# A change to a kernel

A Trainium2 kernel in Tile. Each change is traced through the code before it is run; then its result is given, and at the end why.

## The inputs

From the reference program:

~~~python
D_MODEL = 1024
BATCH = 1
SEQ = 2048
DEPTH = 1
EXPAND = 2
D_INNER = EXPAND * D_MODEL
D_SB = D_INNER // 2
D_SSD = D_INNER - D_SB
SB_HEAD_DIM = 64
SB_HEADS = D_SB // SB_HEAD_DIM
SB_BLOCK = 128
SSD_HEAD_DIM = 64
SSD_HEADS = D_SSD // SSD_HEAD_DIM
SSD_GROUPS = 2
SSD_STATE = 128
SSD_CHUNK = 128
CONV_W = 4
CONV_DIM = D_SSD + 2 * SSD_GROUPS * SSD_STATE
D_IN_PROJ = 4 * D_SB + D_SSD + CONV_DIM + SSD_HEADS
EPS = 1e-6
kernel_name = "hymba_stickbreaking_ssd_layer"
_drawn_inputs = setup_inputs
def setup_inputs(seed: int = 0) -> dict:
    key = jax.random.key(seed)
    ks = jax.random.split(key, 14)
    f32 = jnp.float32
    x = jax.random.normal(ks[0], (BATCH, SEQ, D_MODEL), f32)
    norm_w = 1.0 + 0.02 * jax.random.normal(ks[1], (DEPTH, D_MODEL), f32)
    w_in = jax.random.normal(ks[2], (DEPTH, D_MODEL, D_IN_PROJ), f32) * D_MODEL ** -0.5
    q_norm_w = 1.0 + 0.02 * jax.random.normal(ks[3], (DEPTH, SB_HEAD_DIM), f32)
    k_norm_w = 1.0 + 0.02 * jax.random.normal(ks[4], (DEPTH, SB_HEAD_DIM), f32)
    conv_w = jax.random.normal(ks[5], (DEPTH, CONV_W, CONV_DIM), f32) * CONV_W ** -0.5
    conv_b = 0.01 * jax.random.normal(ks[6], (DEPTH, CONV_DIM), f32)
    u = jax.random.uniform(ks[7], (DEPTH, SSD_HEADS), f32)
    dt0 = jnp.exp(u * (math.log(0.1) - math.log(0.001)) + math.log(0.001))
    dt_bias = dt0 + jnp.log(-jnp.expm1(-dt0))
    A_log = jnp.log(jax.random.uniform(ks[8], (DEPTH, SSD_HEADS), f32, minval=1.0, maxval=16.0))
    D_skip = 1.0 + 0.02 * jax.random.normal(ks[9], (DEPTH, SSD_HEADS), f32)
    sb_norm_w = 1.0 + 0.02 * jax.random.normal(ks[10], (DEPTH, D_SB), f32)
    ssd_norm_w = 1.0 + 0.02 * jax.random.normal(ks[11], (DEPTH, D_SSD), f32)
    w_out = jax.random.normal(ks[12], (DEPTH, D_INNER, D_MODEL), f32) * D_INNER ** -0.5
    return {"x": x, "norm_w": norm_w, "w_in": w_in, "q_norm_w": q_norm_w,
            "k_norm_w": k_norm_w, "conv_w": conv_w, "conv_b": conv_b,
            "dt_bias": dt_bias, "A_log": A_log, "D_skip": D_skip,
            "sb_norm_w": sb_norm_w, "ssd_norm_w": ssd_norm_w, "w_out": w_out}
def setup_inputs(seed=0):
    import zlib
    import numpy as np
    out = dict(_drawn_inputs(seed))
    spreads = {}
    factors = {'q_norm_w': 8.0,
     'k_norm_w': 8.0,
     'conv_b': 7.279,
     'D_skip': 7.032,
     'sb_norm_w': 5.843,
     'ssd_norm_w': 5.686}
    for name, (base, spread) in spreads.items():
        noise = np.random.default_rng([zlib.crc32(name.encode()), seed]).standard_normal(out[name].shape)
        drawn = base * np.exp(spread * noise) if base else spread * noise
        out[name] = __import__('jax').numpy.asarray(drawn.astype(out[name].dtype))
    for name, factor in factors.items():
        out[name] = (out[name] * factor).astype(out[name].dtype)
    return out
~~~

## The kernel

This version passes the check below.

~~~python
from contextlib import ExitStack
import concourse.bass as bass
import concourse.tile as tile
from concourse import mybir
from concourse.masks import make_identity
from concourse._compat import with_exitstack
F32 = mybir.dt.float32
F32R = mybir.dt.float32r
BF16 = mybir.dt.bfloat16
I32 = mybir.dt.int32
AF = mybir.ActivationFunctionType
ALU = mybir.AluOpType
AX = mybir.AxisListType
PSUM = bass.MemoryType.PSUM
P = 128
DM = 1024
KT = DM // P
SEQ = 2048
HALF = 1024
NP = 8
EPS = 1e-6
NEG = -1.0e30
V_NW, V_QW, V_KW, V_CW, V_CB, V_D, V_SBW, V_SSW, V_AL, V_DTB, V_N = 0, 8, 9, 10, 58, 70, 78, 86, 94, 110, 111
SG_BC, SG_X0, SG_X1, SG_Z0, SG_Z1, SG_PAIR = 0, 1, 2, 3, 4, 5
def f32(t):
    return t.bitcast(F32)
@with_exitstack
def hybrid_layer_kernel(ctx: ExitStack, tc: tile.TileContext, x, wA, wdt, vec, w_out, out):
    nc = tc.nc
    te, ve, sc, gp = nc.tensor, nc.vector, nc.scalar, nc.gpsimd
    ysb_d = nc.dram_tensor("ysb_scr", [NP, P, SEQ], F32).ap()
    yss_d = nc.dram_tensor("yss_scr", [NP, P, SEQ], F32).ap()
    kc_d = nc.dram_tensor("kc_scr", [2 * NP, 2, P, 512], F32).ap()
    vc_d = nc.dram_tensor("vc_scr", [2 * NP, 2, P, 4, P], F32).ap()
    acs_d = nc.dram_tensor("acs_scr", [2, P, P], F32).ap()
    psum = ctx.enter_context(tc.tile_pool(name="psum", bufs=1, space=PSUM))
    const = ctx.enter_context(tc.tile_pool(name="const", bufs=1))
    def ps(tag):
        return psum.tile([P, 512], F32, name=tag, bufs={"z": 3, "t": 2, "av": 1, "pj": 2}[tag])
    vt = const.tile([P, V_N], F32, name="vt")
    nc.sync.dma_start(vt, vec)
    ident = const.tile([P, P], F32, name="ident")
    make_identity(nc, ident)
    identb = const.tile([P, P], BF16, name="identb")
    ve.tensor_copy(identb, ident)
    ones = const.tile([P, P], F32, name="ones")
    ve.memset(ones, 1.0)
    tri = const.tile([P, P], F32, name="tri")
    gp.affine_select(tri, ones, [[1, P]], ALU.is_ge, 0.0, base=0, channel_multiplier=-1)
    maskf = const.tile([P, P], F32, name="maskf")
    ve.memset(maskf, NEG)
    gp.affine_select(maskf, maskf, [[1, P]], ALU.is_ge, 0.0, base=0, channel_multiplier=-1)
    maskb = const.tile([P, P], BF16, name="maskb")
    ve.tensor_copy(maskb, maskf)
    zero1 = const.tile([P, 1], F32, name="zero1")
    ve.memset(zero1, 0.0)
    hist = const.tile([P, 12, 3], F32, name="hist")
    ve.memset(hist, 0.0)
    carry = const.tile([P, 16, 64], F32, name="carry")
    ve.memset(carry, 0.0)
    wdr = const.tile([P, KT, 16], F32, name="wdr")
    nc.sync.dma_start(wdr, wdt)
    wdh = const.tile([P, KT, 16], F32R, name="wdh")
    ve.tensor_copy(wdh, wdr)
    wdl = const.tile([P, KT, 16], F32R, name="wdl")
    ve.tensor_sub(wdl, wdr, f32(wdh))
    a_bc = const.tile([P, 16], F32, name="a_bc")
    a_t = const.tile([P, 16], F32, name="a_t")
    sc.activation(a_t, vt[:, V_AL:V_AL + 16], AF.Sigmoid, scale=-1.0)
    sc.activation(a_bc, vt[:, V_AL:V_AL + 16], AF.Sigmoid)
    ve.reciprocal(a_t, a_t)
    ve.scalar_tensor_tensor(a_bc, a_bc, -1.0, a_t, ALU.mult, ALU.mult)
    def rsqrt(pool, ss, n, inv, tag):
        xv = pool.tile([P, n], F32, name=tag + "x")
        y = pool.tile([P, n], F32, name=tag + "y")
        t = pool.tile([P, n], F32, name=tag + "t")
        ve.tensor_scalar(xv, ss, inv, EPS, ALU.mult, ALU.add)
        ve.tensor_scalar(y.bitcast(I32), xv.bitcast(I32), -0.5, 1597463007.0, ALU.mult, ALU.add)
        for _ in range(3):
            ve.scalar_tensor_tensor(t, xv, -0.5, y, ALU.mult, ALU.mult)
            ve.tensor_mul(t, t, y)
            ve.scalar_tensor_tensor(y, t, 1.5, y, ALU.add, ALU.mult)
        return y
    def main_part():
        with ExitStack() as mctx:
            hp = mctx.enter_context(tc.tile_pool(name="hp", bufs=1))
            wp = mctx.enter_context(tc.tile_pool(name="wp", bufs=1))
            for H in range(2):
                half(H, hp, wp)
    def load_w(wp, sg):
        wh, wl = [], []
        for kt in range(KT):
            raw = wp.tile([P, 512], F32, name="wraw", bufs=3)
            nc.sync.dma_start(raw, wA[sg, kt])
            h = wp.tile([P, 512], F32R, name="wh", bufs=8)
            sc.copy(h, raw)
            l = wp.tile([P, 512], F32R, name="wl", bufs=8)
            gp.tensor_sub(l, raw, f32(h))
            wh.append(h)
            wl.append(l)
        return wh, wl
    def half(H, hp, wp):
        hh = [[hp.tile([P, 512], F32R, name=f"hh{k}_{q}") for q in range(2)] for k in range(KT)]
        hl = [[hp.tile([P, 512], F32R, name=f"hl{k}_{q}") for q in range(2)] for k in range(KT)]
        with tc.tile_pool(name="xp", bufs=2) as xp:
            for q in range(2):
                t0 = H * HALF + q * 512
                xt = xp.tile([P, 4, DM], F32, name="xt")
                ss = xp.tile([P, 4], F32, name="ss")
                for t in range(4):
                    nc.sync.dma_start(xt[:, t, :], x[t0 + t * P:t0 + (t + 1) * P, :])
                    junk = xp.tile([P, DM], F32, name="junk")
                    sc.activation(junk, xt[:, t, :], AF.Square, accum_out=ss[:, t:t + 1])
                r = rsqrt(xp, ss, 4, 1.0 / DM, "nx")
                for t in range(4):
                    ve.tensor_scalar_mul(xt[:, t, :], xt[:, t, :], r[:, t:t + 1])
                for kt in range(KT):
                    tp = ps("t")
                    for t in range(4):
                        te.transpose(tp[:, t * P:(t + 1) * P], xt[:, t, kt * P:(kt + 1) * P], ident)
                    w = vt[:, V_NW + kt:V_NW + kt + 1]
                    sc.activation(hh[kt][q], tp, AF.Copy, scale=w)
                    ve.scalar_tensor_tensor(hl[kt][q], tp, w, f32(hh[kt][q]), ALU.mult, ALU.subtract)
        def proj_t(wts, cs, q, m=P):
            pj = ps("pj")
            wh, wl = wts
            for kt in range(KT):
                a, b = wh[kt][:, cs], wl[kt][:, cs]
                te.matmul(pj[:m], a, hh[kt][q], start=(kt == 0), stop=False)
                te.matmul(pj[:m], a, hl[kt][q], start=False, stop=False)
                te.matmul(pj[:m], b, hh[kt][q], start=False, stop=(kt == KT - 1))
            return pj
        ssd(H, wp, proj_t)
        attention(H, wp, hh, hl, proj_t)
    def ssd(H, wp, proj_t):
        with tc.tile_pool(name="sp", bufs=1) as sp:
            def small(name):
                return sp.tile([P, P], F32, name=name)
            xdt = small("xdt")
            for q in range(2):
                pj = proj_t(([wdh[:, k, :] for k in range(KT)], [wdl[:, k, :] for k in range(KT)]),
                            slice(0, 16), q, m=16)
                dtT = sp.tile([16, 512], F32, name="dtT")
                sc.activation(dtT, pj[:16], AF.Identity, bias=vt[0:16, V_DTB:V_DTB + 1])
                tp = ps("t")
                for i in range(4):
                    te.transpose(tp[:, i * 16:(i + 1) * 16], dtT[:, i * P:(i + 1) * P], ident[:16, :16])
                ve.tensor_copy(xdt[:, q * 64:(q + 1) * 64], tp[:, 0:64])
            s = small("s_")
            t = small("t_")
            sc.activation(t, xdt, AF.Abs)
            sc.activation(s, t, AF.Sigmoid, scale=-1.0)
            ve.tensor_scalar(t, s, -1.0, 2.0, ALU.mult, ALU.add)
            ve.reciprocal(t, t)
            ve.tensor_mul(s, s, t)
            ve.tensor_mul(t, s, s)
            pl = small("pl")
            ve.tensor_scalar_mul(pl, t, 1.0 / 17.0)
            for d in (15.0, 13.0, 11.0, 9.0, 7.0, 5.0, 3.0):
                ve.scalar_tensor_tensor(pl, pl, 1.0 / d, t, ALU.add, ALU.mult)
            ve.scalar_tensor_tensor(pl, pl, 1.0, s, ALU.add, ALU.mult)
            ve.tensor_scalar(t, xdt, 0.0, 0.5, ALU.max, ALU.mult)
            ve.tensor_add(pl, pl, t)
            dt = small("dt")
            ve.tensor_scalar_mul(dt, pl, 2.0)
            dA = small("dA")
            ve.tensor_tensor(dA.rearrange("p (c h) -> p c h", h=16), dt.rearrange("p (c h) -> p c h", h=16),
                             a_bc.unsqueeze(1).broadcast_to([P, 8, 16]), op=ALU.mult)
            p1 = ps("t")
            te.matmul(p1[:, :P], tri, dA, start=True, stop=True)
            acs = small("acs")
            sc.copy(acs, p1[:, :P])
            p2 = ps("t")
            te.matmul(p2[:, :P], ones, dA, start=True, stop=True)
            te.transpose(p2[:, P:2 * P], acs, ident)
            acT = small("acT")
            sc.copy(acT, p2[:, P:2 * P])
            nc.sync.dma_start(acs_d[H], acT)
            dec = small("dec")
            dte = small("dte")
            ve.tensor_sub(dte, p2[:, :P], acs)
            XT = [sp.tile([P, HALF], F32, name=f"XT{g}") for g in range(12)]
            for sg in (SG_BC, SG_X0, SG_X1):
                wts = load_w(wp, sg)
                for gi in range(4):
                    g = 8 + gi if sg == SG_BC else (sg - SG_X0) * 4 + gi
                    cw = [vt[:, V_CW + g * 4 + i:V_CW + g * 4 + i + 1] for i in range(4)]
                    cb_ = vt[:, V_CB + g:V_CB + g + 1]
                    for q in range(2):
                        pj = proj_t(wts, slice(gi * P, (gi + 1) * P), q)
                        u = sp.tile([P, 515], F32, name="u", bufs=2)
                        gp.tensor_copy(u[:, 0:3], hist[:, g, :])
                        sc.copy(u[:, 3:515], pj)
                        gp.tensor_copy(hist[:, g, :], u[:, 512:515])
                        xc = sp.tile([P, 512], F32, name="xc", bufs=2)
                        sc.activation(xc, u[:, 0:512], AF.Identity, scale=cw[0], bias=cb_)
                        ve.scalar_tensor_tensor(xc, u[:, 1:513], cw[1], xc, ALU.mult, ALU.add)
                        ve.scalar_tensor_tensor(xc, u[:, 2:514], cw[2], xc, ALU.mult, ALU.add)
                        ve.scalar_tensor_tensor(xc, u[:, 3:515], cw[3], xc, ALU.mult, ALU.add)
                        sg_ = sp.tile([P, 512], F32, name="sg", bufs=2)
                        sc.activation(sg_, xc, AF.Sigmoid)
                        gp.tensor_mul(XT[g][:, q * 512:(q + 1) * 512], xc, sg_)
            sc.activation(dec, p2[:, :P], AF.Exp)
            sc.activation(dte, dte, AF.Exp)
            for c in range(8):
                csl = slice(c * P, (c + 1) * P)
                xd = sp.tile([P, 16, 64], F32, name="xd")
                xdd = sp.tile([P, 16, 64], F32, name="xdd")
                for b in range(2):
                    tp = ps("t")
                    for j in range(4):
                        te.transpose(tp[:, j * P:(j + 1) * P], XT[b * 4 + j][:, csl], ident)
                    hs = slice(c * 16 + b * 8, c * 16 + b * 8 + 8)
                    ve.tensor_tensor(xd[:, b * 8:(b + 1) * 8, :], tp.rearrange("p (h d) -> p h d", d=64),
                                     dt[:, hs].unsqueeze(2).broadcast_to([P, 8, 64]), op=ALU.mult)
                    gp.tensor_tensor(xdd[:, b * 8:(b + 1) * 8, :], xd[:, b * 8:(b + 1) * 8, :],
                                     dte[:, hs].unsqueeze(2).broadcast_to([P, 8, 64]), op=ALU.mult)
                tp = ps("t")
                for g in range(2):
                    te.transpose(tp[:, g * P:(g + 1) * P], XT[8 + g][:, csl], ident)
                    te.matmul(tp[:, (2 + g) * P:(3 + g) * P], XT[8 + g][:, csl], XT[10 + g][:, csl],
                              start=True, stop=True)
                bn = sp.tile([P, 2, P], F32, name="bn", bufs=2)
                sc.copy(bn, tp[:, 0:256].rearrange("p (g n) -> p g n", g=2))
                cb = sp.tile([P, 2, P], F32, name="cb", bufs=2)
                ve.tensor_tensor(cb, tp[:, 256:512].rearrange("p (g n) -> p g n", g=2),
                                 tri.unsqueeze(1).broadcast_to([P, 2, P]), op=ALU.mult)
                ea = sp.tile([P, 8, P], F32, name="ea", bufs=1)
                for par in range(2):
                    src = acs_d[H, c * 16 + par, :]
                    nc.sync.dma_start(ea[par * 64:(par + 1) * 64], bass.AP(
                        tensor=src.tensor, offset=src.offset, ap=[[0, 64], [2 * P, 8], [1, P]]))
                for b in range(2):
                    sc.activation(ea[:, b * 4:(b + 1) * 4, :], ea[:, b * 4:(b + 1) * 4, :], AF.Exp)
                for g in range(2):
                    yd = ps("z")
                    yo = ps("z")
                    for hq in range(2):
                        h0 = g * 8 + hq * 4
                        lm = sp.tile([P, 4, P], F32, name="lm", bufs=3)
                        src = acs_d[H, c * 16 + h0, :]
                        nc.sync.dma_start(lm, bass.AP(tensor=src.tensor, offset=src.offset,
                                                      ap=[[0, P], [P, 4], [1, P]]))
                        for i in range(4):
                            ve.tensor_scalar(lm[:, i, :], lm[:, i, :], acs[:, c * 16 + h0 + i:c * 16 + h0 + i + 1],
                                             0.0, ALU.subtract, ALU.min)
                        sc.activation(lm, lm, AF.Exp)
                        gp.tensor_tensor(lm, lm, cb[:, g, :].unsqueeze(1).broadcast_to([P, 4, P]), op=ALU.mult)
                        for i in range(4):
                            h = h0 + i
                            r0 = (i % 2) * 64
                            j = (h0 + i) // 2 - g * 4
                            te.matmul(yd[r0:r0 + 64, j * P:(j + 1) * P], xd[:, h, :], lm[:, i, :],
                                      start=True, stop=True)
                    for j in range(4):
                        h = g * 8 + 2 * j
                        te.matmul(yo[:, j * P:(j + 1) * P], carry[:, h:h + 2, :], XT[10 + g][:, csl],
                                  start=True, stop=True)
                    eg = ea[:, g * 4:(g + 1) * 4, :]
                    ve.tensor_tensor(eg, yo.rearrange("p (j t) -> p j t", t=P), eg, op=ALU.mult)
                    ve.tensor_tensor(eg, yd.rearrange("p (j t) -> p j t", t=P), eg, op=ALU.add)
                    for j in range(4):
                        xg = XT[g * 4 + j][:, csl]
                        ve.scalar_tensor_tensor(xg, xg, vt[:, V_D + g * 4 + j:V_D + g * 4 + j + 1], eg[:, j, :],
                                                ALU.mult, ALU.add)
                    st = ps("av")
                    te.matmul(st, bn[:, g, :], xdd[:, g * 8:(g + 1) * 8, :], start=True, stop=True)
                    cg = carry[:, g * 8:(g + 1) * 8, :]
                    ve.tensor_tensor(cg, cg, dec[:, c * 16 + g * 8:c * 16 + g * 8 + 8].unsqueeze(2)
                                     .broadcast_to([P, 8, 64]), op=ALU.mult)
                    ve.tensor_tensor(cg, st.rearrange("p (h d) -> p h d", d=64), cg, op=ALU.add)
            for sg in (SG_Z0, SG_Z1):
                wts = load_w(wp, sg)
                for gi in range(4):
                    j = (sg - SG_Z0) * 4 + gi
                    for q in range(2):
                        pj = proj_t(wts, slice(gi * P, (gi + 1) * P), q)
                        gz = sp.tile([P, 512], F32, name="sg", bufs=2)
                        sc.activation(gz, pj, AF.Sigmoid)
                        ve.tensor_mul(gz, pj, gz)
                        yv = XT[j][:, q * 512:(q + 1) * 512]
                        gp.tensor_mul(yv, yv, gz)
                        nc.sync.dma_start(yss_d[j, :, H * HALF + q * 512:H * HALF + (q + 1) * 512], yv)
    def attention(H, wp, hh, hl, proj_t):
        with tc.tile_pool(name="ap", bufs=1) as ap_:
            for p in range(NP):
                wts = load_w(wp, SG_PAIR + p)
                wh, wl = wts
                qs, ms, vs, gs = [], [], [], []
                for q in range(2):
                    V = ap_.tile([P, 4, 2, P], F32R, name="V", bufs=3)
                    raw = ap_.tile([P, 4, 256], F32, name="raw", bufs=2)
                    ss = ap_.tile([P, 4, 4], F32, name="ss", bufs=2)
                    for t in range(4):
                        tsl = slice(t * P, (t + 1) * P)
                        pj = ps("pj")
                        for kt in range(KT):
                            a, b = hh[kt][q][:, tsl], hl[kt][q][:, tsl]
                            te.matmul(pj[:, :384], a, wh[kt][:, 0:384], start=(kt == 0), stop=False)
                            te.matmul(pj[:, :384], a, wl[kt][:, 0:384], start=False, stop=False)
                            te.matmul(pj[:, :384], b, wh[kt][:, 0:384], start=False, stop=(kt == KT - 1))
                        sq = ap_.tile([P, 4, 64], F32, name="sq", bufs=1)
                        sc.activation(sq, pj[:, :256].rearrange("p (g d) -> p g d", d=64), AF.Square)
                        sc.copy(raw[:, t, :], pj[:, :256])
                        ve.reduce_sum(ss[:, t, :], sq, axis=AX.X)
                        vflat = V[:, t].rearrange("p e c -> p (e c)")
                        vhi = bass.AP(tensor=vflat.tensor, offset=vflat.offset, ap=[vflat.ap[0], [192, 2], [1, 64]])
                        vlo = vflat[:, 64:192].rearrange("p (e d) -> p e d", d=64)
                        vin = pj[:, 256:384].rearrange("p (e d) -> p e d", d=64)
                        sc.copy(vhi, vin)
                        ve.tensor_tensor(vlo, vin, f32(vhi), op=ALU.subtract)
                    r = rsqrt(ap_, ss.rearrange("p t g -> p (t g)"), 16, 1.0 / 64, "qk")
                    rv = raw.rearrange("p t (g d) -> p (t g) d", d=64)
                    ve.tensor_tensor(rv, rv, r.unsqueeze(2).broadcast_to([P, 16, 64]), op=ALU.mult)
                    AB = [ap_.tile([P, 2, 512], F32R, name="AB", bufs=3) for _ in range(2)]
                    M = [ap_.tile([P, 512], F32R, name="M", bufs=5) for _ in range(2)]
                    for qk in range(2):
                        tp = ps("t")
                        for t in range(4):
                            te.transpose(tp[:, t * P:(t + 1) * P], raw[:, t, qk * P:(qk + 1) * P], ident)
                        dst = [a[:, 0, :] for a in AB] if qk == 0 else M
                        for e in range(2):
                            own = slice(e * 64, e * 64 + 64)
                            oth = slice(64 - e * 64, 128 - e * 64)
                            w = vt[own, V_QW + qk:V_QW + qk + 1]
                            sc.activation(dst[e][own], tp[own], AF.Copy, scale=w)
                            ve.scalar_tensor_tensor(dst[e][oth], tp[own], w, f32(dst[e][own]), ALU.mult, ALU.subtract)
                    for e in range(2):
                        for a0, b0 in ((0, 64), (64, 0)):
                            nc.sync.dma_start(f32(AB[e][a0:a0 + 64, 1, :]), f32(AB[e][b0:b0 + 64, 0, :]))
                    if H == 0:
                        for e in range(2):
                            nc.sync.dma_start(kc_d[2 * p + e, q], f32(M[e]))
                            nc.sync.dma_start(vc_d[2 * p + e, q], f32(V[:, :, e, :]))
                    pj = proj_t(wts, slice(384, 512), q)
                    gz = ap_.tile([P, 512], F32, name="gz", bufs=2)
                    sc.activation(gz, pj, AF.Sigmoid)
                    ve.tensor_mul(gz, pj, gz)
                    qs.append(AB)
                    ms.append(M)
                    vs.append(V)
                    gs.append(gz)
                for q in range(2):
                    Q = 2 * H + q
                    y = ap_.tile([P, 512], F32, name="y", bufs=2)
                    for e in range(2):
                        head(H, ap_, p, e, q, Q, qs[q][e], ms, vs, gs[q], y)
                    nc.sync.dma_start(ysb_d[p, :, Q * 512:(Q + 1) * 512], y)
    def head(H, ap_, p, e, q, Q, AB, ms, vs, gz, y):
        av = ps("av")
        prev = [None] * 4
        for c in range(Q, -1, -1):
            cq = c - 2 * H
            if cq >= 0:
                M, V = ms[cq][e], vs[cq][:, :, e, :]
            else:
                M = ap_.tile([P, 512], F32R, name="Mc", bufs=2)
                nc.sync.dma_start(f32(M), kc_d[2 * p + e, c])
                V = ap_.tile([P, 4, P], F32R, name="Vc", bufs=2)
                nc.sync.dma_start(f32(V), vc_d[2 * p + e, c])
            diag = c == Q
            ws = []
            for i in range(4):
                nk = (i + 1) * P if diag else 512
                isl = slice(i * P, (i + 1) * P)
                zp = ps("z")
                te.matmul(zp[:, :nk], AB[:, 0, isl], M[:, :nk], start=True, stop=False)
                te.matmul(zp[:, :nk], AB[:, 1, isl], M[:, :nk], start=False, stop=not diag)
                if diag:
                    te.matmul(zp[:, isl], identb, maskb, start=False, stop=True)
                w = ap_.tile([P, 512], F32, name="w", bufs=6)
                sc.activation(w[:, :nk], zp[:, :nk], AF.Sigmoid, scale=0.125)
                sc.activation(zp[:, :nk], zp[:, :nk], AF.Sigmoid, scale=-0.125)
                pp = ap_.tile([P, 513], F32, name="pp", bufs=6)
                if diag:
                    gp.memset(pp[:, nk:nk + 1], 1.0)
                    init = 1.0
                else:
                    gp.tensor_copy(pp[:, nk:nk + 1], prev[i][:, 0:1])
                    init = prev[i][:, 0:1]
                ve.tensor_tensor_scan(pp[:, 0:nk][:, ::-1], zp[:, 0:nk][:, ::-1],
                                      zero1[:, 0:1].broadcast_to([P, nk]), init, ALU.mult, ALU.add)
                gp.tensor_mul(w[:, :nk], w[:, :nk], pp[:, 1:nk + 1])
                prev[i] = pp
                ws.append(w)
            for j in range(4):
                lo = j if diag else 0
                tp = ps("t")
                for i in range(lo, 4):
                    te.transpose(tp[:, i * P:(i + 1) * P], ws[i][:, j * P:(j + 1) * P], ident)
                rs = slice(lo * P, 512)
                th = ap_.tile([P, 512], F32R, name="th", bufs=2)
                sc.copy(th[:, rs], tp[:, rs])
                tl = ap_.tile([P, 512], F32R, name="tl", bufs=2)
                ve.tensor_tensor(tl[:, rs], tp[:, rs], f32(th[:, rs]), op=ALU.subtract)
                te.matmul(av[:, rs], V[:, j, :], th[:, rs], start=(diag and j == 0), stop=False)
                te.matmul(av[:, rs], V[:, j, :], tl[:, rs], start=False, stop=(c == 0 and j == 3))
        own = slice(e * 64, e * 64 + 64)
        oth = slice(64 - e * 64, 128 - e * 64)
        sc.copy(y[own], av[oth])
        ve.tensor_tensor(y[own], av[own], y[own], op=ALU.add)
        gp.tensor_mul(y[own], y[own], gz[own])
    def out_part():
        with tc.tile_pool(name="op", bufs=1) as op:
            wh, wl = {}, {}
            for kt in range(16):
                raw = op.tile([P, DM], F32, name="woraw", bufs=2)
                nc.sync.dma_start(raw, w_out[kt * P:(kt + 1) * P, :])
                wh[kt] = op.tile([P, DM], F32R, name=f"woh{kt}")
                wl[kt] = op.tile([P, DM], F32R, name=f"wol{kt}")
                sc.copy(wh[kt], raw)
                ve.tensor_sub(wl[kt], raw, f32(wh[kt]))
            for t in range(SEQ // P):
                tsl = slice(t * P, (t + 1) * P)
                res = op.tile([P, DM], F32, name="res", bufs=2)
                nc.sync.dma_start(res, x[tsl, :])
                for br, (src, off) in enumerate(((ysb_d, V_SBW), (yss_d, V_SSW))):
                    yr = op.tile([P, 8, P], F32, name="yr", bufs=2)
                    nc.sync.dma_start(yr, src[:, :, tsl].rearrange("k p t -> p k t"))
                    sq = op.tile([P, 8, P], F32, name="sq", bufs=1)
                    sc.activation(sq, yr, AF.Square)
                    sqs = op.tile([P, P], F32, name="sqs", bufs=2)
                    ve.reduce_sum(sqs, sq.rearrange("p k t -> p t k"), axis=AX.X)
                    mp = ps("t")
                    te.matmul(mp[:, 0:2], sqs, ones[:, 0:2], start=True, stop=True)
                    ms_ = op.tile([P, 1], F32, name="ms", bufs=2)
                    ve.tensor_copy(ms_, mp[:, 0:1])
                    r = rsqrt(op, ms_, 1, 1.0 / DM, "ro")
                    yh = op.tile([P, 8, P], F32R, name="yh", bufs=2)
                    yl = op.tile([P, 8, P], F32R, name="yl", bufs=2)
                    gp.tensor_tensor(yr, yr, vt[:, off:off + 8].unsqueeze(2).broadcast_to([P, 8, P]), op=ALU.mult)
                    sc.copy(yh, yr)
                    ve.tensor_sub(yl, yr, f32(yh))
                    for ch in range(2):
                        cs = slice(ch * 512, (ch + 1) * 512)
                        acc = ps("z")
                        for k in range(8):
                            kt = br * 8 + k
                            te.matmul(acc, yh[:, k, :], wh[kt][:, cs], start=(k == 0), stop=False)
                            te.matmul(acc, yh[:, k, :], wl[kt][:, cs], start=False, stop=False)
                            te.matmul(acc, yl[:, k, :], wh[kt][:, cs], start=False, stop=(k == 7))
                        ve.scalar_tensor_tensor(res[:, cs], acc, r[:, 0:1], res[:, cs], ALU.mult, ALU.add)
                nc.sync.dma_start(out[tsl, :], res)
    main_part()
    out_part()
def _layout(inp):
    import numpy as np
    w_in = inp["w_in"][0]
    kp = w_in.reshape(KT, P, w_in.shape[1])
    groups = [np.r_[6144:6656], np.r_[5120:5632], np.r_[5632:6144], np.r_[4096:4608], np.r_[4608:5120]]
    for p in range(NP):
        c = np.arange(p * P, (p + 1) * P)
        groups.append(np.concatenate([c, 1024 + c, 2048 + c, 3072 + c]))
    wA = np.ascontiguousarray(np.stack([kp[:, :, g] for g in groups]))
    wdt = np.ascontiguousarray(kp[:, :, 6656:6672].transpose(1, 0, 2))
    vec = np.zeros((P, V_N), w_in.dtype)
    vec[:, V_NW:V_NW + 8] = inp["norm_w"][0].reshape(8, P).T
    vec[:, V_QW] = np.tile(inp["q_norm_w"][0], 2)
    vec[:, V_KW] = np.tile(inp["k_norm_w"][0], 2)
    vec[:, V_CW:V_CW + 48] = inp["conv_w"][0].reshape(4, 12, P).transpose(2, 1, 0).reshape(P, 48)
    vec[:, V_CB:V_CB + 12] = inp["conv_b"][0].reshape(12, P).T
    vec[:, V_D:V_D + 8] = np.repeat(inp["D_skip"][0], 64).reshape(8, P).T
    vec[:, V_SBW:V_SBW + 8] = inp["sb_norm_w"][0].reshape(8, P).T
    vec[:, V_SSW:V_SSW + 8] = inp["ssd_norm_w"][0].reshape(8, P).T
    vec[:, V_AL:V_AL + 16] = np.tile(inp["A_log"][0], (P, 1))
    vec[:16, V_DTB] = inp["dt_bias"][0]
    return {"x": inp["x"][0], "wA": wA, "wdt": wdt, "vec": vec, "w_out": inp["w_out"][0]}
def kernel(**inputs):
    import numpy as _np
    import concourse.bacc as _bacc
    import concourse.tile as _tile
    from concourse import mybir as _mybir
    from concourse.bass_utils import run_bass_kernel_spmd as _run
    nc = _bacc.Bacc("TRN2", target_bir_lowering=False, num_devices=1)
    arrays, args = {}, []
    for name, a in _layout({k: _np.asarray(v) for k, v in inputs.items()}).items():
        a = _np.ascontiguousarray(a)
        arrays[f"in_{name}_dram"] = a
        args.append(nc.dram_tensor(f"in_{name}_dram", a.shape, _mybir.dt.from_np(a.dtype), kind="ExternalInput").ap())
    args.append(nc.dram_tensor("out_0_dram", (SEQ, DM), F32, kind="ExternalOutput").ap())
    with _tile.TileContext(nc) as tc:
        hybrid_layer_kernel(tc, *args)
    r = _run(nc, [arrays], core_ids=[0])
    return r.results[0]["out_0_dram"].reshape(1, SEQ, DM)
~~~

## The check

Each version is built for the chip and then run in the instruction-level simulator with its race detector on. The run must end, and the outputs must be finite and agree with the reference within bounds. A version can fail by a data race, a semaphore race, a deadlock, NaN or inf, wrong values, a read of memory that it has not written, or a refusal by the build. The simulator fills memory that was never written with NaN and refuses most reads of bytes that still belong to an earlier tile. Tile gives a tile its slot at its first write; tiles of one tag take their slots in the order in which the code first writes them, while other ready work may be reordered; a deadlock over slots is found when the kernel is built.

## Change 1, to the kernel above

~~~diff
--- before.py
+++ after.py
@@ -32,6 +32,7 @@
     yss_d = nc.dram_tensor("yss_scr", [NP, P, SEQ], F32).ap()
     kc_d = nc.dram_tensor("kc_scr", [2 * NP, 2, P, 512], F32).ap()
     vc_d = nc.dram_tensor("vc_scr", [2 * NP, 2, P, 4, P], F32).ap()
+    vb_d = nc.dram_tensor("vb_scr", [NP, P], F32).ap()
     acs_d = nc.dram_tensor("acs_scr", [2, P, P], F32).ap()
     psum = ctx.enter_context(tc.tile_pool(name="psum", bufs=1, space=PSUM))
     const = ctx.enter_context(tc.tile_pool(name="const", bufs=1))
@@ -52,8 +53,6 @@
     gp.affine_select(maskf, maskf, [[1, P]], ALU.is_ge, 0.0, base=0, channel_multiplier=-1)
     maskb = const.tile([P, P], BF16, name="maskb")
     ve.tensor_copy(maskb, maskf)
-    zero1 = const.tile([P, 1], F32, name="zero1")
-    ve.memset(zero1, 0.0)
     hist = const.tile([P, 12, 3], F32, name="hist")
     ve.memset(hist, 0.0)
     carry = const.tile([P, 16, 64], F32, name="carry")
@@ -93,7 +92,7 @@
             raw = wp.tile([P, 512], F32, name="wraw", bufs=3)
             nc.sync.dma_start(raw, wA[sg, kt])
             h = wp.tile([P, 512], F32R, name="wh", bufs=8)
-            sc.copy(h, raw)
+            gp.tensor_scalar(h, raw, 1.0, 0.0, ALU.mult, ALU.add)
             l = wp.tile([P, 512], F32R, name="wl", bufs=8)
             gp.tensor_sub(l, raw, f32(h))
             wh.append(h)
@@ -289,6 +288,7 @@
                 qs, ms, vs, gs = [], [], [], []
                 for q in range(2):
                     V = ap_.tile([P, 4, 2, P], F32R, name="V", bufs=3)
+                    vr = ap_.tile([P, 4, P], F32, name="vr", bufs=2)
                     raw = ap_.tile([P, 4, 256], F32, name="raw", bufs=2)
                     ss = ap_.tile([P, 4, 4], F32, name="ss", bufs=2)
                     for t in range(4):
@@ -303,12 +303,28 @@
                         sc.activation(sq, pj[:, :256].rearrange("p (g d) -> p g d", d=64), AF.Square)
                         sc.copy(raw[:, t, :], pj[:, :256])
                         ve.reduce_sum(ss[:, t, :], sq, axis=AX.X)
-                        vflat = V[:, t].rearrange("p e c -> p (e c)")
-                        vhi = bass.AP(tensor=vflat.tensor, offset=vflat.offset, ap=[vflat.ap[0], [192, 2], [1, 64]])
-                        vlo = vflat[:, 64:192].rearrange("p (e d) -> p e d", d=64)
-                        vin = pj[:, 256:384].rearrange("p (e d) -> p e d", d=64)
-                        sc.copy(vhi, vin)
-                        ve.tensor_tensor(vlo, vin, f32(vhi), op=ALU.subtract)
+                        sc.copy(vr[:, t, :], pj[:, 256:384])
+                    vs_ = ap_.tile([P, 4, P], F32, name="vs", bufs=1)
+                    if H == 0 and q == 0:
+                        gp.memset(vs_[0:1, 0, :], 0.0)
+                    elif q == 0:
+                        nc.sync.dma_start(vs_[0:1, 0, :], vb_d[p:p + 1, :])
+                    else:
+                        nc.sync.dma_start(vs_[0:1, 0, :], vprev[P - 1:P, 3, :])
+                    nc.sync.dma_start(vs_[0:1, 1:4, :], vr[P - 1:P, 0:3, :])
+                    nc.sync.dma_start(vs_[1:P], vr[0:P - 1])
+                    if H == 0 and q == 1:
+                        nc.sync.dma_start(vb_d[p:p + 1, :], vr[P - 1:P, 3, :])
+                    vprev = vr
+                    gp.tensor_sub(vs_, vr, vs_)
+                    vflat = V.rearrange("p t e c -> p (t e c)")
+                    vhi = bass.AP(tensor=vflat.tensor, offset=vflat.offset,
+                                  ap=[vflat.ap[0], [256, 4], [192, 2], [1, 64]])
+                    vlo = bass.AP(tensor=vflat.tensor, offset=vflat.offset + 64,
+                                  ap=[vflat.ap[0], [256, 4], [64, 2], [1, 64]])
+                    vin = vs_.rearrange("p t (e d) -> p t e d", d=64)
+                    gp.tensor_scalar(vhi, vin, 1.0, 0.0, ALU.mult, ALU.add)
+                    gp.tensor_tensor(vlo, vin, f32(vhi), op=ALU.subtract)
                     r = rsqrt(ap_, ss.rearrange("p t g -> p (t g)"), 16, 1.0 / 64, "qk")
                     rv = raw.rearrange("p t (g d) -> p (t g) d", d=64)
                     ve.tensor_tensor(rv, rv, r.unsqueeze(2).broadcast_to([P, 16, 64]), op=ALU.mult)
@@ -368,20 +384,13 @@
                 te.matmul(zp[:, :nk], AB[:, 1, isl], M[:, :nk], start=False, stop=not diag)
                 if diag:
                     te.matmul(zp[:, isl], identb, maskb, start=False, stop=True)
-                w = ap_.tile([P, 512], F32, name="w", bufs=6)
-                sc.activation(w[:, :nk], zp[:, :nk], AF.Sigmoid, scale=0.125)
+                be = ap_.tile([P, 512], F32, name="be", bufs=3)
+                sc.activation(be[:, :nk], zp[:, :nk], AF.Sigmoid, scale=0.125)
                 sc.activation(zp[:, :nk], zp[:, :nk], AF.Sigmoid, scale=-0.125)
-                pp = ap_.tile([P, 513], F32, name="pp", bufs=6)
-                if diag:
-                    gp.memset(pp[:, nk:nk + 1], 1.0)
-                    init = 1.0
-                else:
-                    gp.tensor_copy(pp[:, nk:nk + 1], prev[i][:, 0:1])
-                    init = prev[i][:, 0:1]
-                ve.tensor_tensor_scan(pp[:, 0:nk][:, ::-1], zp[:, 0:nk][:, ::-1],
-                                      zero1[:, 0:1].broadcast_to([P, nk]), init, ALU.mult, ALU.add)
-                gp.tensor_mul(w[:, :nk], w[:, :nk], pp[:, 1:nk + 1])
-                prev[i] = pp
+                w = ap_.tile([P, 512], F32, name="w", bufs=8)
+                ve.tensor_tensor_scan(w[:, 0:nk][:, ::-1], zp[:, 0:nk][:, ::-1], be[:, 0:nk][:, ::-1],
+                                      0.0 if diag else prev[i][:, 0:1], ALU.mult, ALU.add)
+                prev[i] = w
                 ws.append(w)
             for j in range(4):
                 lo = j if diag else 0
~~~

### Trace

1. The diff, hunk by hunk.
 - DRAM scratch `vb_d` [8, 128] is added.
 - Constant `zero1` goes.
 - In `load_w` the high part `h` moves from `sc.copy` to `gp.tensor_scalar(h, raw, 1.0, 0.0, ...)`, tags `wraw` and `wh`.
 - In `attention`, tile `vr` [P,4,128] (2 slots) is new, and V is no longer filled inside the t loop.
 - After that loop `vs_` (tag `vs`, 1 slot) takes `vr` moved down one token through DMAs, then `vr - vs_`, and `vhi`/`vlo` of V are written by GpSimd.
 - In `head`, tag `pp` goes, `be` (3 slots) comes, `w` grows from 6 to 8 slots. The scan takes `be` as its second stream, writes `w`, and starts at 0.0 or `prev[i][:, 0:1]`.

2. Is the algebra the same? The old code had b_j = sigmoid(z), P_j the suffix product of (1 - b), and weight b_j * P_{j+1} = P_{j+1} - P_j. The new state is S_j = (1 - b_j) S_{j+1} + b_j, so S_j = 1 - P_j and the weight is S_j - S_{j+1}. Summing (S_j - S_{j+1}) v_j with S = 0 past the last key gives the sum of S_j (v_j - v_{j-1}) with v_{-1} = 0. The weights sent to the matmul are S and V holds differences, so the identity holds if the shift and the seeds are right.

3. Seeds and mask. On the diagonal, `maskf` keeps -1e30 where k >= p. There `be` is 0 and the rewritten `zp` is 1, so S stays at the 0.0 seed until the first allowed key. Row 0 ends all zero. Columns beyond nk = (i+1)*128 would also have S = 0, so skipping blocks i < j drops only zeros. For c < Q the seed is `prev[i][:, 0:1]`, column 0 of the later chunk's `w`, which the reversed scan writes last. That is S of the next key.

4. The shift. Token t*128+p sits at [p, t]. `vs_[1:P]` takes `vr[0:P-1]`, that is [127,4,128] on both sides. `vs_[0:1, 1:4]` takes `vr[127, 0:3]`. The corner [0, 0] has three cases:
 - H=0, q=0: zero by memset.
 - q=1: `vprev[P - 1:P, 3, :]`, where `vprev` is the q=0 `vr` of the same pair, still in the other of two slots.
 - H=1, q=0: `vb_d[p:p+1]`, stored at H=0, q=1 from token 1023.

 All of `vs_` is covered before `gp.tensor_sub(vs_, vr, vs_)`, and `vprev` is bound at q=0 before q=1 uses it. The DRAM round trip has a tracked store before its load, a whole half earlier in program order. The Trainium skill's DMA page says the same queue orders nothing; only the completion semaphore does, and Tile emits that wait on the overlap of `vb_d`, `vr` and `vs_` accesses.

5. V layout. Per t the row is 256 wide: head 0 is [hi, lo], head 1 is [lo, hi]. `vhi` steps [256,4],[192,2],[1,64], covering 0..63 and 192..255. `vlo` starts at 64 with [256,4],[64,2],[1,64], covering 64..191. Together they fill 4*256 elements, all within one partition. `vin` is [P,4,2,64], so shapes agree with three free dimensions, and the vector page names three 3-D patterns for such an instruction. The cached `vc_d` store follows in code and receives differences, consistent with H=1. In `head`, `own` and `oth` still pick hi and lo sums.

6. Are the operands legal? `gp.tensor_scalar` reads `raw` or `vs_` and writes F32R, all in SBUF; PSUM is touched only by `sc.copy(vr[:, t, :], pj[:, 256:384])` on ScalarE. GpSimd already writes F32R through `gp.tensor_sub(l, ...)`. The subtraction that forms the low part reads the stored `h`, so hi + lo equals the source however the high part rounds. The scan has one PSUM tensor (`zp`) and one SBUF tensor (`be`), both starting at partition 0. The PSUM page allows at most one tensor from PSUM and does not count pointer scalars. `zero1` has no reader left: its only use was the replaced scan.

7. In-place access. `be` is read from `zp` before the second sigmoid overwrites `zp` on the same engine; the scan follows. `gp.tensor_sub` on identical positions touches each partition only from its own core, so no other core's partitions are read.

8. Unwritten bytes. On the diagonal `w` is written to nk columns. Transposes use `ws[i]` for i >= j, at most column (j+1)*128 <= nk. `prev[i]` reads column 0. Nothing beyond is read.

9. Slots. For Q = 3, c=3 takes w slots 0..3, c=2 takes 4..7 while reading 0..3 as seeds, and c=1 reuses 0..3 after the scans of c=2 and the transposes of c=3, both earlier in code. `be` returns after its scan. `vs_` at q=1 awaits `vlo` of q=0, which needs a V slot. Pair p uses V slots 0 and 1, pair p+1 uses slot 2 and then one of those two, freed by heads of p that do not need p+1. `vr` releases `pj` without any V slot. In `load_w`, `h` waits for readers of the previous group, as `l` on GpSimd does. No cycle appears.

10. Space in bytes per partition during attention.
 - Constants: 448+512+256+512+512+512+256+160+4096+1536+128 = 8928.
 - `hp`: 32*2048 = 65536. `wp`: 19*2048 = 38912.
 - `ap`: V 12288, vr 4096, raw 8192, ss 128, sq 1024, vs 2048, rsqrt 192, AB 12288, M 10240, gz 4096, y 4096, Mc 4096, Vc 4096, be 6144, w 16384, th 4096, tl 4096 = 97600.

 The total is 210976. The SBUF page gives 224 - 16 = 208 KiB, 212992, as roughly usable. That leaves 2016 bytes, tight but within.

11. Precision. The weights are now near 1 rather than sparse, so up to 2048 differences telescope in fp32. Query and key weights scaled by 8 make z steep, so S is mostly 0 or 1. Rounding is near 1e-7 a term, some 1e-6 to 1e-5 over a row, against values near 1. `th` + `tl` and hi + lo keep the splits near full fp32. A mismatch between the two sigmoids shifts S only by that relative error.

12. Weighing. No ordering, shape or value fault was found. The remaining doubts are the 2016 byte margin and the added rounding. The riskiest new access is the chunk-boundary read of `vb_d` and `vprev`; `nc.sync.dma_start(vb_d[p:p+1, :], vr[P - 1:P, 3, :])` under H == 0 and q == 1 closes it. The forecast is a pass.

Verdict before the run: it passes the check (chance of passing: 83 in 100).

### Result

The version passed the check.

## Why change 1 passed

A near version was refused by the build:

~~~text
ValueError: Not enough space for pool "ap" with 97.3125 kb per partition, max_allocated=0 in MemoryType.SB. There was 97.125 kb per partition left
  Pool allocated at kernel.py:284
  line 491, in kernel: hybrid_layer_kernel(tc, *args)
~~~

From that version to this one:

~~~diff
--- before.py
+++ after.py
@@ -385,5 +385,5 @@
                 if diag:
                     te.matmul(zp[:, isl], identb, maskb, start=False, stop=True)
-                be = ap_.tile([P, 512], F32, name="be", bufs=4)
+                be = ap_.tile([P, 512], F32, name="be", bufs=3)
                 sc.activation(be[:, :nk], zp[:, :nk], AF.Sigmoid, scale=0.125)
                 sc.activation(zp[:, :nk], zp[:, :nk], AF.Sigmoid, scale=-0.125)
~~~

The tightest place is SBUF space for pool `ap`, and `be = ap_.tile([P, 512], F32, name="be", bufs=3)` keeps it inside. A `be` slot is 512 * 4 = 2048 bytes per partition. The near version asked for a fourth slot, and the message gives 97.3125 kb needed against 97.125 kb left, 192 bytes too many. One slot less makes 95.3125 kb, 97600 bytes, exactly the trace's sum for the pool, with 99456 - 97600 = 1856 bytes to spare. The rule comes from the message: a pool whose slots exceed the space left is refused. The SBUF page's 208 KiB is only an approximate usable size.

Three slots suffice because each `be` dies at its scan, while `w` must live on as seed and transpose source, which is why it has eight.

The algebra holds: `w` carries S, V carries `vr - vs_`, and the first token gets `gp.memset(vs_[0:1, 0, :], 0.0)`. The boundary at 1024 passes through `vb_d`, stored under `if H == 0 and q == 1:` and loaded in the later half. No run shown removes one of those lines, so their failures are not run.

On a chip. No chip run of this version is shown, and a pass in the simulator leaves that open.

The trace in hindsight. The forecast was right. Step 10 decided it: its pool sum of 97600 bytes is the message's 97.3125 kb less one 2048-byte slot. Its "leaves 2016 bytes" is false: the message leaves 99456 bytes for `ap`, so the spare is 1856. Counted against 208 KiB, the listed tiles come to 160 bytes less than is taken; whether other bytes are held or the usable size is smaller is not printed.

Step 12 repeats "2016 byte margin" with the same error, and the store it quotes closes only the `vb_d` read, not the `vprev` read. Step 9's "No cycle appears" skipped `AB`, four tiles per pair on three slots; the q=0, e=0 head needs only chunks up to its own Q, so it can free one. Step 11's rounding sizes were an estimate; the pass settles the space and accuracy doubts for the simulator.

To carry over. When a change adds tiles or slots to a nearly full SBUF pool, add the pool in bytes and leave room for bytes the tile list does not account for, since the SBUF page's usable size is only approximate.
